# Filler matmuls in the GLA intra-chunk scores and a new issue order for the sample-output matmuls on the tensor engine

A Trainium2 kernel in raw Bass, reviewed for correctness before it was run.

## The reference

~~~python
import math
import jax, jax.numpy as jnp
from jax import lax
import numpy as np
D_MODEL = 1024
BATCH = 1
SEQ = 512
DEPTH = 2
DEC_BATCH = 8
DEC_SEQ = 1
PAST_LEN = 512
PAGE_SIZE = 128
M_HEADS = 4
M_HEAD_DIM = 128
G_HEADS = 4
G_KEY_DIM = 64
G_VAL_DIM = 128
G_GATE_RANK = 16
G_GATE_TAU = 16.0
A_HEADS = 8
A_QK_DIM = 64
A_V_DIM = 128
CHUNK = 64
Q_BLOCK = 128
FFN_HIDDEN = 2816
CONV_WIDTH = 3
NORM_EPS = 1e-6
N_REC_LAYERS = (DEPTH + 1) // 2
N_ATT_LAYERS = DEPTH // 2
M_W = M_HEADS * M_HEAD_DIM
GK_W = G_HEADS * G_KEY_DIM
GV_W = G_HEADS * G_VAL_DIM
REC_IN_SIZES = (M_W, M_W, M_W, M_W, M_HEADS, M_HEADS, GK_W, GK_W, GV_W, GV_W, G_GATE_RANK)
REC_IN_W = sum(REC_IN_SIZES)
REC_OUT_W = M_W + GV_W
A_QK_W = A_HEADS * 2 * A_QK_DIM
A_V_W = A_HEADS * A_V_DIM
ATT_IN_W = 2 * A_QK_W + A_V_W
kernel_name = 'hybrid_mlstm_gla_diffattn_convffn_step'
def rms_norm(x, gain):
    xf = x.astype(jnp.float32)
    y = xf * lax.rsqrt(jnp.mean(xf * xf, axis=-1, keepdims=True) + NORM_EPS)
    return (y * gain.astype(jnp.float32)).astype(x.dtype)
def _to_chunks(a, L):
    B, T, H = a.shape[:3]
    a = a.reshape((B, T // L, L, H) + a.shape[3:])
    return jnp.moveaxis(a, (1, 3), (0, 2))
def _from_chunks(a):
    a = jnp.moveaxis(a, (0, 2), (1, 3))
    return a.reshape((a.shape[0], a.shape[1] * a.shape[2]) + a.shape[3:])
def mlstm_chunkwise(q, k, v, i_pre, f_pre, c0, n0, m0):
    f32 = jnp.float32
    T = q.shape[1]
    L = CHUNK if T % CHUNK == 0 else T
    mask = jnp.tril(jnp.ones((L, L), dtype=bool))
    xs = (_to_chunks(q.astype(f32), L), _to_chunks(k.astype(f32), L), _to_chunks(v.astype(f32), L),
          _to_chunks(i_pre.astype(f32), L), _to_chunks(jax.nn.log_sigmoid(f_pre.astype(f32)), L))
    def step(carry, chunk):
        c, n, m = carry
        qc, kc, vc, ic, lfc = chunk
        b = jnp.cumsum(lfc, axis=-1)
        inter = b + m[..., None]
        intra = jnp.where(mask, b[..., :, None] - b[..., None, :] + ic[..., None, :], -jnp.inf)
        m_t = jnp.maximum(inter, jnp.max(intra, axis=-1))
        w_inter = jnp.exp(inter - m_t)
        s = jnp.einsum('bhtd,bhsd->bhts', qc, kc) * jnp.exp(intra - m_t[..., None])
        num = w_inter[..., None] * jnp.einsum('bhvk,bhtk->bhtv', c, qc) + jnp.einsum('bhts,bhsv->bhtv', s, vc)
        den = w_inter * jnp.einsum('bhk,bhtk->bht', n, qc) + jnp.sum(s, axis=-1)
        h = num / jnp.maximum(jnp.abs(den), jnp.exp(-m_t))[..., None]
        m_new = m_t[..., -1]
        w_end = jnp.exp(b[..., -1:] - b + ic - m_new[..., None])
        decay = jnp.exp(b[..., -1] + m - m_new)
        c_new = decay[..., None, None] * c + jnp.einsum('bhs,bhsv,bhsk->bhvk', w_end, vc, kc)
        n_new = decay[..., None] * n + jnp.einsum('bhs,bhsk->bhk', w_end, kc)
        return (c_new, n_new, m_new), h
    (c, n, m), hs = lax.scan(step, (c0.astype(f32), n0.astype(f32), m0.astype(f32)), xs)
    return _from_chunks(hs), c, n, m
def gla_chunked(q, k, v, log_a, s0):
    f32 = jnp.float32
    T = q.shape[1]
    L = CHUNK if T % CHUNK == 0 else T
    mask = jnp.tril(jnp.ones((L, L), dtype=bool))[:, :, None]
    xs = (_to_chunks(q.astype(f32), L), _to_chunks(k.astype(f32), L), _to_chunks(v.astype(f32), L),
          _to_chunks(log_a.astype(f32), L))
    def step(s, chunk):
        qc, kc, vc, lac = chunk
        bc = jnp.cumsum(lac, axis=2)
        o_inter = jnp.einsum('bhtk,bhkv->bhtv', qc * jnp.exp(bc), s)
        decay = jnp.exp(jnp.where(mask, bc[:, :, :, None, :] - bc[:, :, None, :, :], -jnp.inf))
        a = jnp.einsum('bhtk,bhsk,bhtsk->bhts', qc, kc, decay)
        o = o_inter + jnp.einsum('bhts,bhsv->bhtv', a, vc)
        b_end = bc[:, :, -1]
        s_new = jnp.exp(b_end)[..., None] * s + jnp.einsum('bhsk,bhsv->bhkv', kc * jnp.exp(b_end[:, :, None, :] - bc), vc)
        return s_new, o
    s, os_ = lax.scan(step, s0.astype(f32), xs)
    return _from_chunks(os_), s
def rec_mixer(h, w_in, b_mgate, w_gate_up, b_gate, m_norm_g, g_norm_g, w_out, c0, n0, m0, s0):
    B, T, _ = h.shape
    f32 = jnp.float32
    idx = np.cumsum(REC_IN_SIZES)[:-1].tolist()
    mq, mk, mv, mo, mi, mf, gq, gk, gv, gg, glr = jnp.split(h @ w_in, idx, axis=-1)
    heads = lambda a, nh: a.reshape(B, T, nh, -1)
    mi = mi + b_mgate[:M_HEADS]
    mf = mf + b_mgate[M_HEADS:]
    hm, c, n, m = mlstm_chunkwise(heads(mq, M_HEADS), heads(mk, M_HEADS) * M_HEAD_DIM ** -0.5,
                                  heads(mv, M_HEADS), mi, mf, c0, n0, m0)
    hm = rms_norm(hm, m_norm_g) * jax.nn.sigmoid(heads(mo, M_HEADS).astype(f32))
    log_a = jax.nn.log_sigmoid((glr @ w_gate_up + b_gate).astype(f32)) / G_GATE_TAU
    hg, s = gla_chunked(heads(gq, G_HEADS) * G_KEY_DIM ** -0.5, heads(gk, G_HEADS), heads(gv, G_HEADS),
                        heads(log_a, G_HEADS), s0)
    hg = rms_norm(hg, g_norm_g) * jax.nn.silu(heads(gg, G_HEADS).astype(f32))
    mix = jnp.concatenate([hm.reshape(B, T, M_W), hg.reshape(B, T, GV_W)], axis=-1).astype(h.dtype)
    return mix @ w_out, c, n, m, s
def att_project(h, w_in, q_g, k_g):
    B, T, _ = h.shape
    q, k, v = jnp.split(h @ w_in, [A_QK_W, 2 * A_QK_W], axis=-1)
    q = rms_norm(q.reshape(B, T, A_HEADS, 2, A_QK_DIM), q_g)
    k = rms_norm(k.reshape(B, T, A_HEADS, 2, A_QK_DIM), k_g)
    return q, k, v.reshape(B, T, A_HEADS, A_V_DIM)
def diff_attend(q, k, v, q_pos, k_pos, lam):
    s = jnp.einsum('bqhcd,bkhcd->bchqk', q, k).astype(jnp.float32) * A_QK_DIM ** -0.5
    s = jnp.where(q_pos[:, None] >= k_pos[None, :], s, -jnp.inf)
    p = jax.nn.softmax(s, axis=-1)
    a = p[:, 0] - lam * p[:, 1]
    return jnp.einsum('bhqk,bkhv->bqhv', a, v.astype(jnp.float32))
def prompt_diff_attention(q, k, v, lam):
    B, T = q.shape[:2]
    qb_len = Q_BLOCK if T % Q_BLOCK == 0 else T
    nb = T // qb_len
    qb = jnp.moveaxis(q.reshape((B, nb, qb_len) + q.shape[2:]), 1, 0)
    pos = jnp.arange(T).reshape(nb, qb_len)
    k_pos = jnp.arange(T)
    out = lax.map(lambda a: diff_attend(a[0], k, v, a[1], k_pos, lam), (qb, pos))
    return jnp.moveaxis(out, 0, 1).reshape(B, T, A_HEADS, A_V_DIM)
def att_output(a, lam_init, out_g, w_out):
    B, T = a.shape[:2]
    o = rms_norm(a, out_g) * (1.0 - lam_init)
    return o.reshape(B, T, A_V_W).astype(w_out.dtype) @ w_out
def conv_ffn(h, w_up, w_gate, conv_w, conv_b, w_down, buf):
    T = h.shape[1]
    u = h @ w_up
    g = h @ w_gate
    up = jnp.concatenate([buf.astype(u.dtype), u], axis=1)
    c = conv_b
    for j in range(CONV_WIDTH):
        c = c + conv_w[j] * up[:, j:j + T]
    y = (jax.nn.gelu(c) * g) @ w_down
    return y, up[:, -(CONV_WIDTH - 1):]
def setup_inputs(seed: int = 0) -> dict:
    key = jax.random.key(seed)
    keys = iter(jax.random.split(key, 48))
    def nrm(shape, scale):
        return jax.random.normal(next(keys), shape, jnp.float32) * scale
    def gain(shape):
        return 1.0 + nrm(shape, 0.02)
    n_pages = PAST_LEN // PAGE_SIZE
    n_pool = (DEC_BATCH * n_pages * 5) // 4
    page_table = jax.random.permutation(next(keys), n_pool)[: DEC_BATCH * n_pages]
    page_table = page_table.reshape(DEC_BATCH, n_pages).astype(jnp.int32)
    f_bias = jnp.linspace(3.0, 6.0, M_HEADS, dtype=jnp.float32)
    return {
        'x_prompt': nrm((BATCH, SEQ, D_MODEL), 1.0),
        'x_sample': nrm((DEC_BATCH, DEC_SEQ, D_MODEL), 1.0),
        'state_mlstm_C': nrm((N_REC_LAYERS, DEC_BATCH, M_HEADS, M_HEAD_DIM, M_HEAD_DIM), 1.0),
        'state_mlstm_n': nrm((N_REC_LAYERS, DEC_BATCH, M_HEADS, M_HEAD_DIM), 1.0),
        'state_mlstm_m': nrm((N_REC_LAYERS, DEC_BATCH, M_HEADS), 1.0),
        'state_gla_S': nrm((N_REC_LAYERS, DEC_BATCH, G_HEADS, G_KEY_DIM, G_VAL_DIM), 0.5),
        'state_ffn_conv': nrm((DEPTH, DEC_BATCH, CONV_WIDTH - 1, FFN_HIDDEN), 1.0),
        'cache_k': nrm((N_ATT_LAYERS, n_pool, PAGE_SIZE, A_HEADS, 2 * A_QK_DIM), 1.0),
        'cache_v': nrm((N_ATT_LAYERS, n_pool, PAGE_SIZE, A_HEADS, A_V_DIM), 1.0),
        'page_table': page_table,
        'norm_mix_g': gain((DEPTH, D_MODEL)),
        'norm_ffn_g': gain((DEPTH, D_MODEL)),
        'rec_w_in': nrm((N_REC_LAYERS, D_MODEL, REC_IN_W), D_MODEL ** -0.5),
        'rec_b_mgate': jnp.concatenate([nrm((N_REC_LAYERS, M_HEADS), 0.1),
                                        f_bias + nrm((N_REC_LAYERS, M_HEADS), 0.1)], axis=-1),
        'rec_w_gate_up': nrm((N_REC_LAYERS, G_GATE_RANK, GK_W), G_GATE_RANK ** -0.5),
        'rec_b_gate': nrm((N_REC_LAYERS, GK_W), 0.1),
        'rec_m_norm_g': gain((N_REC_LAYERS, M_HEAD_DIM)),
        'rec_g_norm_g': gain((N_REC_LAYERS, G_VAL_DIM)),
        'rec_w_out': nrm((N_REC_LAYERS, REC_OUT_W, D_MODEL), REC_OUT_W ** -0.5),
        'att_w_in': nrm((N_ATT_LAYERS, D_MODEL, ATT_IN_W), D_MODEL ** -0.5),
        'att_q_norm_g': gain((N_ATT_LAYERS, A_QK_DIM)),
        'att_k_norm_g': gain((N_ATT_LAYERS, A_QK_DIM)),
        'att_lambda_q1': nrm((N_ATT_LAYERS, A_QK_DIM), 0.1),
        'att_lambda_k1': nrm((N_ATT_LAYERS, A_QK_DIM), 0.1),
        'att_lambda_q2': nrm((N_ATT_LAYERS, A_QK_DIM), 0.1),
        'att_lambda_k2': nrm((N_ATT_LAYERS, A_QK_DIM), 0.1),
        'att_out_norm_g': gain((N_ATT_LAYERS, A_V_DIM)),
        'att_w_out': nrm((N_ATT_LAYERS, A_V_W, D_MODEL), A_V_W ** -0.5),
        'ffn_w_up': nrm((DEPTH, D_MODEL, FFN_HIDDEN), D_MODEL ** -0.5),
        'ffn_w_gate': nrm((DEPTH, D_MODEL, FFN_HIDDEN), D_MODEL ** -0.5),
        'ffn_conv_w': nrm((DEPTH, CONV_WIDTH, FFN_HIDDEN), CONV_WIDTH ** -0.5),
        'ffn_conv_b': nrm((DEPTH, FFN_HIDDEN), 0.02),
        'ffn_w_down': nrm((DEPTH, FFN_HIDDEN, D_MODEL), FFN_HIDDEN ** -0.5),
    }
def reference(x_prompt, x_sample, state_mlstm_C, state_mlstm_n, state_mlstm_m, state_gla_S, state_ffn_conv,
              cache_k, cache_v, page_table, norm_mix_g, norm_ffn_g, rec_w_in, rec_b_mgate, rec_w_gate_up,
              rec_b_gate, rec_m_norm_g, rec_g_norm_g, rec_w_out, att_w_in, att_q_norm_g, att_k_norm_g,
              att_lambda_q1, att_lambda_k1, att_lambda_q2, att_lambda_k2, att_out_norm_g, att_w_out,
              ffn_w_up, ffn_w_gate, ffn_conv_w, ffn_conv_b, ffn_w_down):
    f32 = jnp.float32
    yp, ys = x_prompt, x_sample
    bp_, db_ = x_prompt.shape[0], x_sample.shape[0]
    t_new = x_sample.shape[1]
    n_pages = page_table.shape[1]
    past = n_pages * PAGE_SIZE
    c_p, c_s, n_p, n_s, m_p, m_s, s_p, s_s = [], [], [], [], [], [], [], []
    k_p, k_s, v_p, v_s, f_p, f_s = [], [], [], [], [], []
    for layer in range(DEPTH):
        j = layer // 2
        hp = rms_norm(yp, norm_mix_g[layer])
        hs = rms_norm(ys, norm_mix_g[layer])
        if layer % 2 == 0:
            w = (rec_w_in[j], rec_b_mgate[j], rec_w_gate_up[j], rec_b_gate[j],
                 rec_m_norm_g[j], rec_g_norm_g[j], rec_w_out[j])
            op, c, n, m, s = rec_mixer(hp, *w,
                                       jnp.zeros((bp_, M_HEADS, M_HEAD_DIM, M_HEAD_DIM), f32),
                                       jnp.zeros((bp_, M_HEADS, M_HEAD_DIM), f32),
                                       jnp.zeros((bp_, M_HEADS), f32),
                                       jnp.zeros((bp_, G_HEADS, G_KEY_DIM, G_VAL_DIM), f32))
            c_p.append(c); n_p.append(n); m_p.append(m); s_p.append(s)
            os_, c, n, m, s = rec_mixer(hs, *w, state_mlstm_C[j], state_mlstm_n[j], state_mlstm_m[j], state_gla_S[j])
            c_s.append(c); n_s.append(n); m_s.append(m); s_s.append(s)
        else:
            lam_init = 0.8 - 0.6 * math.exp(-0.3 * layer)
            lam = (jnp.exp(jnp.sum(att_lambda_q1[j].astype(f32) * att_lambda_k1[j].astype(f32)))
                   - jnp.exp(jnp.sum(att_lambda_q2[j].astype(f32) * att_lambda_k2[j].astype(f32))) + lam_init)
            qp, kp, vp = att_project(hp, att_w_in[j], att_q_norm_g[j], att_k_norm_g[j])
            ap = prompt_diff_attention(qp, kp, vp, lam)
            qs, ks, vs = att_project(hs, att_w_in[j], att_q_norm_g[j], att_k_norm_g[j])
            past_k = cache_k[j, page_table].reshape(db_, past, A_HEADS, 2, A_QK_DIM).astype(ks.dtype)
            past_v = cache_v[j, page_table].reshape(db_, past, A_HEADS, A_V_DIM).astype(vs.dtype)
            kk = jnp.concatenate([past_k, ks], axis=1)
            vv = jnp.concatenate([past_v, vs], axis=1)
            as_ = diff_attend(qs, kk, vv, past + jnp.arange(t_new), jnp.arange(past + t_new), lam)
            op = att_output(ap, lam_init, att_out_norm_g[j], att_w_out[j])
            os_ = att_output(as_, lam_init, att_out_norm_g[j], att_w_out[j])
            k_p.append(kp.reshape(kp.shape[:3] + (2 * A_QK_DIM,))); v_p.append(vp)
            k_s.append(ks.reshape(ks.shape[:3] + (2 * A_QK_DIM,))); v_s.append(vs)
        yp = yp + op.astype(yp.dtype)
        ys = ys + os_.astype(ys.dtype)
        fw = (ffn_w_up[layer], ffn_w_gate[layer], ffn_conv_w[layer], ffn_conv_b[layer], ffn_w_down[layer])
        fp, bufp = conv_ffn(rms_norm(yp, norm_ffn_g[layer]), *fw,
                            jnp.zeros((bp_, CONV_WIDTH - 1, FFN_HIDDEN), yp.dtype))
        fs, bufs = conv_ffn(rms_norm(ys, norm_ffn_g[layer]), *fw, state_ffn_conv[layer])
        f_p.append(bufp); f_s.append(bufs)
        yp = yp + fp.astype(yp.dtype)
        ys = ys + fs.astype(ys.dtype)
    return (yp, ys,
            jnp.stack(c_p), jnp.stack(c_s), jnp.stack(n_p), jnp.stack(n_s), jnp.stack(m_p), jnp.stack(m_s),
            jnp.stack(s_p), jnp.stack(s_s),
            jnp.stack(k_p), jnp.stack(k_s), jnp.stack(v_p), jnp.stack(v_s),
            jnp.stack(f_p), jnp.stack(f_s))
_drawn_inputs = setup_inputs
def setup_inputs(seed=0):
    import zlib
    import numpy as np
    out = dict(_drawn_inputs(seed))
    spreads = {}
    factors = {'rec_m_norm_g': 5.813,
     'rec_g_norm_g': 5.55,
     'att_q_norm_g': 6.846,
     'att_k_norm_g': 3.492,
     'att_lambda_k2': 4.949,
     'att_out_norm_g': 6.357,
     'ffn_conv_b': 3.654}
    for name, (base, spread) in spreads.items():
        noise = np.random.default_rng([zlib.crc32(name.encode()), seed]).standard_normal(out[name].shape)
        drawn = base * np.exp(spread * noise) if base else spread * noise
        out[name] = __import__('jax').numpy.asarray(drawn.astype(out[name].dtype))
    for name, factor in factors.items():
        out[name] = (out[name] * factor).astype(out[name].dtype)
    return out
~~~

## The kernel before

This version passed the check below.

Parts that the change does not touch are left out, as marked.

~~~python
import math
from contextlib import ExitStack
import concourse.bass as bass
import numpy as np
from concourse import mybir
P = 128
D_MODEL, T, B = 1024, 512, 8
NT = T + B
HALF = NT // 2
KT = D_MODEL // P
M_HEADS, G_PAIRS, A_HEADS, A_QK = 4, 2, 8, 64
G_KEY = 64
FFN = 2816
FT = FFN // P
KD = FT // 2
PAGE, PAGES, POOL = 128, 4, 40
EPS = 1e-6
LC_M = 128
NC_M = T // LC_M
LC_G = 128
NC_G = T // LC_G
BLK, WIDE = 32, 64
FAR, NEAR = (64, 32), (16, 8, 4, 2)
LEVELS = FAR + NEAR
LAM_INIT = 0.8 - 0.6 * math.exp(-0.3)
NEG = -1e30
S_REC_IN = 29
S_OUT = 8
S_FFN = 2 * FT
S_DOWN = 16
RAW = 4
PHASES = [("rec_in", S_REC_IN, KT), ("rec_out", S_OUT, KT), ("ffn0", S_FFN, KT), ("down0", S_DOWN, KD),
          ("att_q", A_HEADS, KT), ("att_kv", 2 * A_HEADS, KT), ("att_out", S_OUT, KT), ("ffn1", S_FFN, KT), ("down1", S_DOWN, KD)]
FIRST_SLABS = [28, 0, 4, 8, 12]
HEAD_SLABS = [[13, 1, 5, 9, 24, 25], [14, 2, 6, 10, 26, 27], [15, 3, 7, 11, 16, 17], [18, 19, 20, 21, 22, 23]]
REC_TILES = FIRST_SLABS + sum(HEAD_SLABS, [])
PER_HEAD = len(HEAD_SLABS[0])
FIRST = {}
# ... lines 39 to 42 left out
N_SLABS = _n
PARAMS = [("g_mix0", KT), ("g_ffn0", KT), ("g_mix1", KT), ("g_ffn1", KT),
# ... lines 45 to 48 left out
CONSTS = [("ident", P), ("ones", P)]
CONSTS_REC = [("causal_T", P), ("ones_lo", P), ("ones_hi", P), ("near", (len(NEAR) + 2) * WIDE),
              ("reset_m", T), ("w_gate_up", G_PAIRS * P)]
CONSTS_ATT = [("causal", P), ("ones_half", P)]
# ... lines 53 to 66 left out
def build(nc, a):
    F32, F32R, I32 = mybir.dt.float32, mybir.dt.float32r, mybir.dt.int32
    ALU, ACT, AX = mybir.AluOpType, mybir.ActivationFunctionType, mybir.AxisListType
    V, S, G, TE = nc.vector, nc.scalar, nc.gpsimd, nc.tensor
    ds = bass.ds
    ctx = ExitStack()
    with ctx:
        END = 229344
# ... lines 75 to 81 left out
        def sem(name):
            return ctx.enter_context(nc.semaphore(name))
# ... lines 84 to 228 left out
        ps = ctx.enter_context(nc.psum_tensor("ps", [P, 8, 512], F32))
# ... lines 230 to 232 left out
        LATE_BANK = (0, 4, 2, 6, 0, 2, 4, 6)
# ... lines 234 to 244 left out
        IDENT, ONES = c_("ident"), c_("ones")
        F_OUT = FIRST["rec_out"]
# ... lines 247 to 385 left out
                for i in range(2):
                    for c in range(2):
                        sp.dma_start(o_rows[16 * b0 + 2 * i + c:16 * b1:4, :], own[:, i, c, 0:P]).then_inc(past_in, 16)
            def sample_pages(h, slabs_):
                for j in range(PAGES):
                    load_page("cache_k", k_pages, k_in, h + 1, j, (oneD, f"mul{j}") if isinstance(h, int) else (aD, f"mul{j}", h))
                for s in range(2):
                    slabs_(s)
                for j in range(PAGES):
                    load_page("cache_v", v_pages, v_in, h + 1, j, (aP, "pv", h))
                store_past(h, aA, h)
            sample_pages(0, lambda u: load_slab("att_kv", KT, 0, 8 + u))
            with sp.Fori(0, (A_HEADS - 2) // 2) as i:
                for w in range(2):
                    sample_pages(2 * i + (1 + w), lambda u: load_slab("att_kv", KT, i, 10 + 2 * w + u))
            wait(sp, zD, "mul3")
            load_past(0, B - 1)
            store_past(B - 1, zA, 0)
            load_past(B - 1, B)
            load_slab("att_kv", KT, 0, 22)
            load_slab("att_kv", KT, 0, 23)
            load_phase("ffn1", (0, S_FFN // 4))
            load_phase("down1", (0, S_DOWN // 4))
        @block.tensor
        def _(pe):
            def multiply(name, hi, lo, i, s, bank, k_at, ks, first, last, ready=None, w_at=0, signal=True, free=None):
                f = FIRST[name]
                buf = (f + s) % 2
                pe.wait_ge(lo_split, 4 * i + (f + s + 1))
                if is_a_wait(4 * i + (f + s - 3)):
                    pe.wait_ge(drained, 4 * i + (f + s - 3))
                for k in range(ks):
                    if ready is not None:
                        pe.wait_ge(*ready(w_at + k))
                    w = slice((w_at + k) * P, (w_at + k + 1) * P)
                    for h in range(2):
                        for w_part, m_part in ((w_hi, hi), (w_hi, lo), (w_lo, hi)):
                            start = first and k == 0 and w_part is w_hi and m_part is hi
                            stop = last and k == ks - 1 and w_part is w_lo
                            ins = TE.matmul(half(bank, h), w_part[:, buf, w],
                                            m_part[:, k_at + k, h * HALF:(h + 1) * HALF], start=start, stop=stop)
                    if free is not None and k < ks - 1:
                        ins.then_inc(free, 1)
                if signal:
                    ins.then_inc(slab_done, 1)
            def first_slab(name, r, bank):
                ready = lambda k: (x_lo, KT * (r - 1) + k + 1)
                multiply(name, h_hi, h_lo, 0, 0, 0, 0, KT - 1, True, False, ready, signal=False)
                pe.wait_ge(summed, KT * r + KT - 1)
                for g in range(2):
                    ins = TE.matmul(half(bank, g), ONES, ssum[:, g * HALF:(g + 1) * HALF], start=True, stop=True)
                ins.then_inc(sP.sem, 1)
                multiply(name, h_hi, h_lo, 0, 0, 0, KT - 1, 1, False, True, ready, w_at=KT - 1)
            def project(name, n, done=0, hi=h_hi, lo=h_lo, last_tiles=None, rooted=None):
                def group(i, slabs=4):
                    for s in range(slabs):
                        if not (isinstance(i, int) and 4 * i + s < done):
                            if rooted is not None and isinstance(i, int) and 4 * i + s == done + 1:
                                wait(pe, sA, "rms", rooted)
                            multiply(name, hi, lo, i, s, 2 * s, 0, KT, True, True,
                                     free=last_tiles if isinstance(i, int) and 4 * i + s == n - 1 else None)
                groups = n // 4
                group(0)
                if groups > 2:
                    with pe.Fori(1, groups) as i:
                        group(i)
                elif groups == 2:
                    group(1)
                if n % 4:
                    group(groups, n % 4)
            def down(name, layer):
                with pe.Fori(0, S_DOWN // 4) as i:
                    for s in range(4):
                        wait(pe, fD, "lo", layer * FT + (KD * (s % 2 + 1) - 1))
                        multiply(name, a_hi, a_lo, i, s, 4 * (s // 2), KD * (s % 2), KD, s % 2 == 0, s % 2 == 1)
            def slab_part(n, buf, ks, bank, hi=h_hi, lo=h_lo):
                if ks[0] == 0:
                    pe.wait_ge(lo_split, n + 1)
                for k in ks:
                    w = slice(k * P, (k + 1) * P)
                    for g in range(2):
                        for w_part, m_part in ((w_hi, hi), (w_hi, lo), (w_lo, hi)):
                            ins = TE.matmul(half(bank, g), w_part[:, buf, w], m_part[:, k, g * HALF:(g + 1) * HALF],
                                            start=k == 0 and w_part is w_hi and m_part is hi,
                                            stop=k == KT - 1 and w_part is w_lo)
                if KT - 1 in ks:
                    ins.then_inc(slab_done, 1)
                return ins
            def norm(bank):
                pe.wait_ge(summed, KT - 1)
                for h in range(2):
                    TE.matmul(half(bank, h), ONES, ssum[:, h * HALF:(h + 1) * HALF], start=True, stop=False)
                pe.wait_ge(squared, KT)
                for h in range(2):
                    ins = TE.matmul(half(bank, h), ONES, sq[:, (KT - 1) % 2, h * HALF:(h + 1) * HALF], start=False, stop=True)
                ins.then_inc(nP.sem, 1)
            pe.wait_ge(par_in, 32)
            norm(6)
            for n in range(len(FIRST_SLABS)):
                if n == 4:
                    pe.wait_ge(drained, 3)
                    wait(pe, gtD, "a")
                    for c in range(NC_M):
                        ins = TE.transpose(ps[:, 5, 4 * c:4 * c + 4], a_row[0:4, c * P:(c + 1) * P], IDENT[0:4, 0:4])
                    ins.then_inc(gtP.sem, 1)
                multiply("rec_in", h_hi, h_lo, 0, n, 2 * (n % 4), 0, KT, True, True,
                         (lambda k: (nD.sem, nD.at(f"lo{k}"))) if n == 0 else None)
            def decay_up(p):
                for n in range(2):
                    ins = TE.matmul(half(6 * p, n), c_("w_gate_up")[64:80, p * P:(p + 1) * P],
                                    gates[64:80, n * HALF:(n + 1) * HALF], start=True, stop=True)
                ins.then_inc(lP.sem, 1)
            def v_chunks(p):
                for hh in range(2):
                    for c in range(NC_G):
                        ins = TE.transpose(ps[:, hh, c * P:(c + 1) * P], z[:, 20 + 2 * p + hh, c * P:(c + 1) * P], IDENT)
                ins.then_inc(vP.sem, 1)
            for h in range(M_HEADS):
                q, k, v = z[:, h, :], z[:, 4 + h, :], z[:, 8 + h, :]
                first = len(FIRST_SLABS) + PER_HEAD * h
                def part(j, k0=0, k1=KT):
                    n = first + j
                    if k0 == 0:
                        pe.wait_ge(drained, n)
                    slab_part(n, n % 2, range(k0, k1), 2)
                if h == 0:
                    pe.wait_ge(drained, len(FIRST_SLABS))
                    wait(pe, gtA, "acol")
                else:
                    wait(pe, mA, "abs", h - 1)
                for c in range(NC_M):
                    t = slice(c * P, (c + 1) * P)
                    ins = TE.matmul(ps[:, 7, t], k[:, t], q[:, t], start=True, stop=True)
                ins.then_inc(mP.sem, 1)
                part(0)
                if h:
                    wait(pe, mA, "rms", h - 1)
                for bank, rows in ((5, v), (4, k)):
                    for c in range(NC_M):
                        ins = TE.transpose(ps[:, bank, c * P:(c + 1) * P], rows[:, c * P:(c + 1) * P], IDENT)
                    ins.then_inc(mP.sem, 1)
                part(1)
                wait(pe, mD, "p", h)
                for c in range(NC_M):
                    t = slice(c * P, (c + 1) * P)
                    if c:
                        wait(pe, mD, f"cn{c - 1}", h)
                    TE.matmul(ps[:, 6, t], v_tok[:, c, :], e_mat[:, c, :], start=True, stop=c == 0)
                    ins = TE.matmul(ps[:, 7, t], ONES, e_mat[:, c, :], start=True, stop=c == 0) if c == 0 else None
                    if c:
                        TE.matmul(ps[:, 6, t], c_n[:, 0:P], q_w[:, t], start=False, stop=True)
                        TE.matmul(ps[:, 7, t], ONES, e_mat[:, c, :], start=True, stop=False)
                        ins = TE.matmul(ps[:, 7, t], c_n[:, P:2 * P], q_w[:, t], start=False, stop=True)
                    ins.then_inc(mP.sem, 1)
# ... lines 540 to 546 left out
                wait(pe, mD, "nq", h)
                TE.matmul(ps[:, 6, 0:B], ONES, nq[:, :], start=True, stop=True).then_inc(mP.sem, 1)
                part(4)
                wait(pe, mA, "sq", h)
                wait(pe, mD, "kv", h)
                for n in range(2):
                    ins = TE.matmul(half(4, n), ONES, sq[:, 0, n * HALF:(n + 1) * HALF], start=True, stop=True)
                ins.then_inc(mP.sem, 1)
                if h < M_HEADS - 1:
                    part(5)
            decay_up(1)
            pe.wait_ge(drained, S_REC_IN - 1)
            slab_part(S_REC_IN - 1, (S_REC_IN - 1) % 2, range(KT // 2), 2).then_inc(early_free, 1)
            wait(pe, lD, "z0")
            wait(pe, lA, "abs0")
            v_chunks(0)
            slab_part(S_REC_IN - 1, (S_REC_IN - 1) % 2, range(KT // 2, KT), 2)
            def early(m, bank, step=1):
                n = F_OUT + m // 2
                pe.wait_ge(lo_split, n + 1)
                for t, (w_part, m_part) in enumerate(((w_hi, h_hi), (w_lo, h_hi), (w_hi, h_lo))):
                    if m == 0 and t == 2:
                        wait(pe, hD, "lo")
                    for k in range(KT // 2):
                        w = slice((m % 2 * 4 + k) * P, (m % 2 * 4 + k + 1) * P)
                        for g in range(2):
                            ins = TE.matmul(ps[:, bank + step * g, 0:HALF], w_part[:, n % 2, w],
                                            m_part[:, k, g * HALF:(g + 1) * HALF], start=t == 0 and k == 0,
                                            stop=t == 2 and k == KT // 2 - 1)
                ins.then_inc(slab_done if m % 2 else early_done, 1)
            def late(c, ks):
                n = F_OUT + S_OUT // 2 + c // 2
                if ks[0] == 0:
                    pe.wait_ge(lo_split, n + 1)
                    if c >= 4:
                        pe.wait_ge(drained, F_OUT + (1, 3, 3, 4)[c - 4])
                for k in ks:
                    w = slice((c % 2 * 4 + k) * P, (c % 2 * 4 + k + 1) * P)
                    for g in range(2):
                        for w_part, m_part in ((w_hi, h_hi), (w_hi, h_lo), (w_lo, h_hi)):
                            ins = TE.matmul(half(LATE_BANK[c], g), w_part[:, n % 2, w],
                                            m_part[:, 4 + k, g * HALF:(g + 1) * HALF],
                                            start=k == 0 and w_part is w_hi and m_part is h_hi,
                                            stop=k == KT // 2 - 1 and w_part is w_lo)
                    if c == S_OUT - 1 and k < KT // 2 - 1:
                        ins.then_inc(tile_free, 1)
                if KT // 2 - 1 in ks:
                    ins.then_inc(slab_done if c % 2 else late_done, 1)
            def sums_of(bank, hh):
                for n in range(2):
                    ins = TE.matmul(half(bank, n), ONES, sq[:, hh, n * HALF:(n + 1) * HALF], start=True, stop=True)
                ins.then_inc(oP.sem, 1)
            def near_levels(p, levels, at_bank):
                for c in range(NC_G):
                    for n, lv in enumerate(levels):
                        for hh in range(2):
                            r = slice(64 * hh, 64 * hh + 64)
                            for blk in range(LC_G // WIDE):
                                t = slice(c * LC_G + blk * WIDE, c * LC_G + (blk + 1) * WIDE)
                                o = slice(blk * WIDE, (blk + 1) * WIDE)
                                w = slice((n * NC_G + c) * WIDE, (n * NC_G + c + 1) * WIDE)
                                key = z[r, 18 + p, t] if lv >= len(LEVELS) else lev[r, lv, t]
                                ins = TE.matmul(ps[o, at_bank + hh, w], key, lev[r, lv, t], start=True, stop=True)
                ins.then_inc(gP.sem, 1)
            wait(pe, hA, "hi")
            wait(pe, vA, "vt")
            early(0, 0)
            pe.wait_ge(drained, S_REC_IN)
            wait(pe, lD, "z1")
            wait(pe, lA, "abs1")
            early(1, 2, 5)
            def within(p):
                wait(pe, dD, "qk_near", p)
                wait(pe, dA, "same", p)
                if p:
                    wait(pe, oA, "rms1", p - 1)
                else:
                    wait(pe, mA, "rms", M_HEADS - 1)
                near_levels(p, (2, 3), 3)
                near_levels(p, (4, 5), 5)
                wait(pe, dD, "qk_far", p)
                wait(pe, rD, "m5" if p else "m0")
                for c in range(NC_G):
                    for hh in range(2):
                        r = slice(64 * hh, 64 * hh + 64)
                        at_ = c * LC_G
                        TE.matmul(ps[0:64, hh, at_ + 64:at_ + 128], lev[r, 0, at_:at_ + 64], lev[r, 0, at_ + 64:at_ + 128],
                                  start=True, stop=True)
                        for b_ in (0, 64):
                            s_, t_ = at_ + b_, at_ + b_ + BLK
                            ins = TE.matmul(ps[b_:b_ + BLK, hh, t_:t_ + BLK], lev[r, 1, s_:s_ + BLK], lev[r, 1, t_:t_ + BLK],
                                            start=True, stop=True)
                ins.then_inc(gP.sem, 1)
                wait(pe, dD, "kd", p)
                if p:
                    wait(pe, oD, "tp0", p - 1)
                else:
                    wait(pe, rD, "m1")
                for c in range(NC_G):
                    ins = TE.transpose(ps[:, 7, c * P:(c + 1) * P], g_kd[:, c * P:(c + 1) * P], IDENT)
                ins.then_inc(gP.sem, 1)
                wait(pe, gD, "n8", p)
                near_levels(p, (6, 7), 3)
            def chunk_states(p):
                wait(pe, gA, "kdt", p)
                wait(pe, vA, "vt", p)
                if p:
                    wait(pe, oD, "tp1", p - 1)
                for c in range(NC_G):
                    for hh in range(2):
                        r = slice(64 * hh, 64 * hh + 64)
                        ins = TE.matmul(ps[r, 2, c * P:(c + 1) * P], g_kdt[:, c, r], g_vt[:, hh, c, :], start=True, stop=True)
                ins.then_inc(gP.sem, 1)
            def chunk_outputs(p):
                wait(pe, gA, "diag", p)
                wait(pe, dD, "qd", p)
                wait(pe, gD, "s3", p)
                for hh, bank in ((0, 7), (1, 2)):
                    for c in range(NC_G):
                        t = slice(c * P, (c + 1) * P)
                        TE.matmul(ps[:, bank, t], g_vt[:, hh, c, :], g_att[:, hh, c, :], start=c == 0, stop=False)
                for c in range(1, NC_G):
                    t = slice(c * P, (c + 1) * P)
                    for hh, bank in ((0, 7), (1, 2)):
                        r = slice(64 * hh, 64 * hh + 64)
                        ins = TE.matmul(ps[:, bank, t], g_s[r, c - 1, :], g_qd[r, t], start=False, stop=c == NC_G - 1)
                ins.then_inc(gP.sem, 1)
            def sample_outputs(p):
                wait(pe, gD, "n0", p)
                wait(pe, gD, "ss", p)
                for hh in range(2):
                    r = slice(64 * hh, 64 * hh + 64)
                    for b in range(B):
                        ins = TE.matmul(ps[:, 5 + hh, 384 + b:385 + b], g_ss[r, b, :], z[r, 16 + p, T + b:T + b + 1],
                                        start=True, stop=True)
                ins.then_inc(gP.sem, 1)
            def out_sums(p):
                wait(pe, oA, "sq0", p)
                wait(pe, rD, "m6" if p else "m3")
                sums_of(3, 0)
                wait(pe, oA, "sq1", p)
                sums_of(5, 1)
            within(0)
            wait(pe, gD, "n2", 0)
            early(2, 5)
            chunk_states(0)
            wait(pe, gD, "n0", 0)
            early(3, 3)
            chunk_outputs(0)
            wait(pe, gA, "far", 0)
            v_chunks(1)
            wait(pe, rD, "m2")
            sample_outputs(0)
            wait(pe, vA, "vt", 1)
            early(4, 0)
            out_sums(0)
            wait(pe, rD, "m4")
            early(5, 0)
            within(1)
            wait(pe, gD, "n2", 1)
            early(6, 5)
            chunk_states(1)
            chunk_outputs(1)
            wait(pe, rD, "m6")
            sample_outputs(1)
            out_sums(1)
            wait(pe, gA, "far", 1)
            early(7, 0)
            wait(pe, rD, "m7")
            wait(pe, oD, "lo1", 0)
            late(0, range(2))
            wait(pe, oA, "rms1", 1)
            late(1, range(2))
            for k in range(2):
                wait(pe, oD, f"lo{k}", 1)
                for c in range(2):
                    late(c, range(2 + k, 3 + k))
            for c in range(2, S_OUT):
                late(c, range(KT // 2))
            pe.wait_ge(drained, FIRST["ffn0"] - 1)
            first_slab("ffn0", 1, 4)
            project("ffn0", S_FFN, done=1, rooted=0)
            down("down0", 0)
            first_slab("att_q", 2, 6)
            project("att_q", A_HEADS, done=1, rooted=1)
            pe.wait_ge(catt_in, 16)
            HALVES = c_("ones_half")
            def sums(bank, n, steps):
                for g in range(2):
                    ins = TE.matmul(half(bank, g), HALVES, sq3[:, n, g * HALF:(g + 1) * HALF], start=True, stop=True)
                ins.then_inc(steps.sem, 1)
            def v_rows(steps):
                for c in range(4):
                    ins = TE.transpose(ps[:, 0, c * P:(c + 1) * P], vn[:, c * P:(c + 1) * P], IDENT)
                ins.then_inc(steps.sem, 1)
            slab = FIRST["att_kv"]
            pe.wait_ge(drained, FIRST["att_q"] + 5)
            pe.wait_ge(n_low, KT)
            slab_part(slab, slab % 2, range(KT // 2), 0, n_hi, n_lo)
            pe.wait_ge(drained, slab)
            wait(pe, lamD, "prod")
            TE.matmul(ps[:, 5, 0:2], ONES[0:64, :], lam[0:64, 0:2], start=True, stop=True).then_inc(lamP.sem, 1)
            wait(pe, bA, "sqs")
            TE.matmul(ps[:, 6, 0:64], HALVES, qs_r[:, :, :].rearrange("p h b -> p (h b)"), start=True,
                      stop=True).then_inc(bP.sem, 1)
            slab_part(slab, slab % 2, range(KT // 2, KT), 0, n_hi, n_lo)
            wait(pe, bD, "qs")
            wait(pe, lamA, "exp")
            TE.transpose(ps[0:64, 5, 0:P], qs[:, :, :].rearrange("p h b -> p (h b)"), IDENT).then_inc(bP.sem, 1)
            wait(pe, bA, "sqq")
            sums(2, 0, bP)
# ... lines 758 to 763 left out
            def score_rows(u, i, bank, steps):
                for c in range(2):
                    g = slice(64 * c, 64 * c + 64)
                    ins = TE.matmul(ps[:, bank + c, 0:(i + 1) * P], qn[g, u, i * P:(i + 1) * P],
                                    kn[g, u, 0:(i + 1) * P], start=True, stop=False)
# ... lines 769 to 771 left out
            def turned_rows(i, steps):
                for c in range(i + 1):
                    ins = TE.transpose(ps[:, 4, c * P:(c + 1) * P], a_att[:, i % 2, c * P:(c + 1) * P], IDENT)
                ins.then_inc(steps.sem, 1)
            def value_sums(u, i, steps):
# ... lines 777 to 780 left out
            def turned_scores(steps):
                for j in range(PAGES):
                    ins = TE.transpose(ps[0:16, 6, j * P:(j + 1) * P], s_sc[:, j, :], IDENT)
                ins.then_inc(steps.sem, 1)
            def page_values(h, steps):
# ... lines 786 to 791 left out
            def head(h, u, first=False):
# ... lines 793 to 857 left out
                wait(pe, aD, "dmx", h)
                TE.matmul(ps[:, 7, 0:16], ONES[0:16, :], s_dm[0:16, :], start=True, stop=True).then_inc(aP.sem, 1)
                wait(pe, aA, "ex3", h)
                sums(2, 1, aP)
                wait(pe, aA, "sqo", h)
                TE.matmul(ps[:, 4, :], ONES, sq3[:, 2, 0:T], start=True, stop=True).then_inc(aP.sem, 1)
                wait(pe, aA, "se", h)
                page_values(h, aP)
                wait(pe, aD, "ls", h)
                wait(pe, aA, "ro", h)
                TE.matmul(ps[:, 4, 0:16], ONES, s_sum[:, :], start=True, stop=True).then_inc(aP.sem, 1)
            head(0, 0, first=True)
            with pe.Fori(0, (A_HEADS - 2) // 2) as i:
                for u in range(2):
                    head(2 * i + (1 + u), 1 - u)
            H = A_HEADS - 1
            f_out = FIRST["att_out"]
            def out_terms(s, g, ks, terms):
                for k in ks:
                    w = slice(k * P, (k + 1) * P)
                    for t in terms:
                        w_part, m_part = ((w_hi, n_hi), (w_lo, n_hi), (w_hi, n_lo))[t]
# ... lines 880 to 901 left out
            wait(pe, zD, "dmx")
            TE.matmul(ps[:, 7, 0:16], ONES[0:16, :], s_dm[0:16, :], start=True, stop=True).then_inc(zP.sem, 1)
            wait(pe, zA, "att1")
            value_sums(1, 1, zP)
# ... lines 906 to 912 left out
            wait(pe, zD, "ls")
            TE.matmul(ps[:, 3, 0:16], ONES, s_sum[:, :], start=True, stop=True).then_inc(zP.sem, 1)
            value_sums(1, 2, zP)
            wait(pe, tG, "new1")
            TE.matmul(ps[:, 1, 0:P], ONES, s_new[:, :], start=True, stop=True).then_inc(tP.sem, 1)
            wait(pe, eA, "hi1")
            pe.wait_ge(lo_split, f_out + 2)
# ... lines 920 to 923 left out
            wait(pe, zA, "sqo")
            TE.matmul(ps[:, 4, :], ONES, sq3[:, 2, 0:T], start=True, stop=True).then_inc(zP.sem, 1)
            out_terms(1, 0, range(4, KT - 1), (0, 1))
            pe.wait_ge(past_in, 8 * 16)
            wait(pe, zA, "orow")
            TE.transpose(ps[:, 6, 0:P], o_rows[:, :], IDENT).then_inc(tP.sem, 1)
            wait(pe, eD, "lo1")
            for s in range(2):
                out_terms(s, 0, range(KT - 1), (2,))
            wait(pe, tA, "sq")
            TE.matmul(ps[:, 7, 2 * P:2 * P + 64], ONES, s_r2[:, 0, :], start=True, stop=True).then_inc(tP.sem, 1)
            wait(pe, eD, "lo2")
            for s in range(2):
# ... lines 937 to 968 left out
        def _(act):
            LN_EXP = "natural_log_exp_and_others"
# ... lines 971 to 1118 left out
            TAU = 1.0 / 16.0
# ... lines 1120 to 1151 left out
            def far_scores(p):
                wait(act, gP, "far", p)
                wait(act, zG, "att")
                far = ps[:, 0:2, :].rearrange("p h (c t) -> p h c t", t=LC_G)
                for r, t in ((slice(0, 64), slice(64, 128)), (slice(0, 32), slice(32, 64)), (slice(64, 96), slice(96, 128))):
                    ins = S.copy(g_att[r, :, :, t], far[r, :, :, t])
                ins.then_inc(gA.sem, 1)
                wait(act, gP, "kdt", p)
                S.copy(g_kdt[:, :, :].rearrange("p c v -> p (c v)"), ps[:, 7, :]).then_inc(gA.sem, 1)
            def near_scores(p):
                wait(act, gD, "n0", p)
                for blk in range(4):
                    r = slice(blk * BLK, (blk + 1) * BLK)
                    ins = S.copy(g_att[r, :, :, r].rearrange("p h c t -> p (h c) t"),
                                 g_near[r, :, :, (blk % 2) * BLK:(blk % 2 + 1) * BLK].rearrange("p h c t -> p (h c) t"))
                ins.then_inc(gA.sem, 1)
            Q_SCALE = float(G_KEY) ** -0.5
# ... lines 1169 to 1252 left out
            F_KV = FIRST["att_kv"]
            act.wait_ge(drained, F_KV)
            S.activation(qs_r[:, :, :], zq[:, :, T:NT], ACT.Square).then_inc(bA.sem, 1)
            act.wait_ge(catt_in, 16)
            S.copy(ident_r, IDENT)
            S.copy(mask_r, c_("causal")).then_inc(bA.sem, 1)
            wait(act, bP, "sqs")
# ... lines 1260 to 1335 left out
            H = A_HEADS - 1
# ... lines 1337 to 1389 left out
        def _(dve):
# ... lines 1391 to 1525 left out
            for c in range(1, NC_M):
                t = slice(c * P, (c + 1) * P)
                V.tensor_scalar(r_inter[:, t], r_intra[:, t], m_run[:, c * P - 1:c * P], None, ALU.add).then_inc(gtD.sem, 1)
            V.tensor_tensor(r_s[:, 0:B], r_s[:, 0:B], m_out[:, 1:1 + B], ALU.subtract).then_inc(gtD.sem, 1)
# ... lines 1530 to 1534 left out
            K_SCALE = float(P) ** -0.5
# ... lines 1536 to 1552 left out
            for h in range(M_HEADS):
# ... lines 1554 to 1565 left out
                for c in range(NC_M):
                    end = e_mat[:, c, P - 1:P]
                    V.tensor_scalar(v_end[:, c, 0, :], v_tok[:, c, :], end, K_SCALE, ALU.mult, ALU.mult)
                    ins = V.tensor_scalar(v_end[:, c, 1, :], ONES, end, K_SCALE, ALU.mult, ALU.mult)
                ins.then_inc(mD.sem, 1)
                wait(dve, mP, "scores", h)
# ... lines 1572 to 1673 left out
            def early_drain(m, bank, step=1):
# ... lines 1675 to 1680 left out
                else:
                    for g in range(2):
                        t = slice(g * HALF, (g + 1) * HALF)
                        ins = V.tensor_tensor(x[:, m, t], x[:, m, t], ps[:, bank + step * g, 0:HALF], ALU.add)
                ins.then_inc(rD.sem, 1)
# ... lines 1686 to 1817 left out
            dve.wait_ge(catt_in, 16)
            def at_(t, h, w=slice(0, NT)):
                return t[:, h, w] if isinstance(h, int) else t[:, ds(h, 1), w].rearrange("p o t -> p (o t)")
            wait(dve, bA, "rqs")
# ... lines 1822 to 1833 left out
            def row_weights(k, pe_steps, steps, r):
                b = k % 2
                w = slice(0, (k + 1) * P)
                V.reciprocal(rs[:, b, :], sm[:, b, :]).then_inc(steps.sem, 1)
                wait(dve, steps, f"r{k}", r)
# ... lines 1839 to 1853 left out
            def spread_least(steps):
                V.tensor_scalar(s_dm[0:16, :], IDENT[0:16, 0:16], s_m[0:16, :], None, ALU.mult).then_inc(steps.sem, 1)
            def page_shift(steps):
                V.tensor_tensor(s_sc[:, :, :], s_sc[:, :, :], cols_(ps[:, 7, 0:16], PAGES), ALU.subtract).then_inc(steps.sem, 1)
            def page_sums(steps):
                V.tensor_reduce(s_sum[:, :], s_sc[:, :, :].rearrange("p j k -> p k j"), AX.X, ALU.add).then_inc(steps.sem, 1)
            def mixed(h, steps):
                V.scalar_tensor_tensor(out=at_(zq, h, slice(0, T)), in0=ps[:, 5, :], scalar=g_o2[:, :], in1=rs3[:, 2, 0:T],
                                       op0=ALU.mult, op1=ALU.mult).then_inc(steps.sem, 1)
            def first_rows():
# ... lines 1864 to 1930 left out
            def head(h, u, i, h0):
# ... lines 1932 to 1951 left out
                V.scalar_tensor_tensor(out=kn[:, 1 - u, :], in0=kraw[:, :], scalar=p_("g_k"), in1=rs3[:, 1, :],
                                       op0=ALU.mult, op1=ALU.mult).then_inc(aD.sem, 1)
                V.tensor_copy(at_(m_all, h, slice(0, 16)), ps[:, 7, 0:16]).then_inc(aD.sem, 1)
                wait(dve, aA, "ro", h)
                mixed(h, aD)
                wait(dve, aP, "sum", h)
                V.tensor_copy(at_(l_all, h, slice(0, 16)), ps[:, 4, 0:16]).then_inc(aD.sem, 1)
            head(0, 0, 0, 0)
            with dve.Fori(0, (A_HEADS - 2) // 2) as i:
                for w in range(2):
                    head(2 * i + (1 + w), 1 - w, i, 1 + w)
            H = A_HEADS - 1
# ... lines 1964 to 2051 left out
        def _(pool):
# ... lines 2053 to 2155 left out
            def head(h, u, first=False, last=False):
                def query_row(b, to):
                    one = slice(b, b + 1) if isinstance(b, int) else ds(b, 1)
                    pool.dma_start(qb[:, to, :].rearrange("p (h k) -> p h k", k=P),
                                   a["q_rows"][:, one, :].rearrange("h o k -> o h k").to_broadcast([P, A_HEADS, P]))\
# ... lines 2161 to 2172 left out
                else:
                    wait(pool, aD, "kn", h - 1)
                one_head = slice(h, h + 1) if isinstance(h, int) else ds(h, 1)
                G.tensor_copy(ks[:, one_head, :], kn[:, u:u + 1, T:NT]).then_inc(aG.sem, 1)
                pool.dma_start(a["o_k"][:, one_head, :], kn[:, u:u + 1, :]).then_inc(kn_out, 16)
# ... lines 2178 to 2192 left out
            for c in range(2):
                g = slice(64 * c, 64 * c + 64)
                G.tensor_tensor(s_new[g, :].rearrange("p (b h c) -> p b h c", b=B, c=2)[:, :, :, c],
                                qs[g, :, :].rearrange("p h b -> p b h"), ks[g, :, :].rearrange("p h b -> p b h"),
# ... lines 2197 to 2230 left out
def constants():
# ... lines 2232 to 2241 left out
    rec = {"causal_T": causal_t, "ones_lo": np.tile(lo, (P, 1)), "ones_hi": np.tile(~lo, (P, 1)),
           "near": np.concatenate(near, axis=1),
           "reset_m": np.tile(t % LC_M != 0, (P, 1))}
# ... lines 2245 to 2248 left out
def kernel(**inputs):
# ... lines 2250 to 2302 left out
    for n, t in arrays.items():
        aps[n] = nc.dram_tensor(f"in_{n}", t.shape, mybir.dt.from_np(t.dtype), kind="ExternalInput").ap()
    for n, shape in outs.items():
        aps[n] = nc.dram_tensor(f"out_{n}", shape, mybir.dt.float32, kind="ExternalOutput").ap()
    aps["rows"] = nc.dram_tensor("rows", (M_HEADS, 2, B, P), mybir.dt.float32, kind="Internal").ap()
    aps["q_rows"] = nc.dram_tensor("q_rows", (A_HEADS, B, P), mybir.dt.float32, kind="Internal").ap()
    aps["v_rows"] = nc.dram_tensor("v_rows", (2 * G_PAIRS, B, P), mybir.dt.float32, kind="Internal").ap()
    aps["gate_rows"] = nc.dram_tensor("gate_rows", (3, M_HEADS, T), mybir.dt.float32, kind="Internal").ap()
    aps["gate_s"] = nc.dram_tensor("gate_s", (M_HEADS, 3 * B), mybir.dt.float32, kind="Internal").ap()
    aps["past"] = nc.dram_tensor("past", (B, P, 2 * P), mybir.dt.float32, kind="Internal").ap()
# ... lines 2313 to 2330 left out
~~~

## The change

The change aims to keep the tensor engine's clock warm through the GLA stage, where it idles while the vector engine prepares the decayed keys and queries. A helper `keep_busy(n)` issues matmuls of two constant tiles into columns 384 to 511 of PSUM bank 7, whose result nobody reads. Ten go before the wait for the far-level operands of the first pair, and two before each odd chunk of the far scores. `sample_outputs` now alternates the two heads of a pair, so that consecutive small matmuls use different row halves of the array and different banks.

~~~diff
--- before.py
+++ after.py
@@ -457,8 +457,11 @@
                 with pe.Fori(0, S_DOWN // 4) as i:
                     for s in range(4):
                         wait(pe, fD, "lo", layer * FT + (KD * (s % 2 + 1) - 1))
                         multiply(name, a_hi, a_lo, i, s, 4 * (s // 2), KD * (s % 2), KD, s % 2 == 0, s % 2 == 1)
+            def keep_busy(n):
+                for _ in range(n):
+                    TE.matmul(ps[:, 7, 3 * P:4 * P], ONES, IDENT, start=True, stop=True)
             def slab_part(n, buf, ks, bank, hi=h_hi, lo=h_lo):
                 if ks[0] == 0:
                     pe.wait_ge(lo_split, n + 1)
                 for k in ks:
@@ -623,11 +626,15 @@
                 else:
                     wait(pe, mA, "rms", M_HEADS - 1)
                 near_levels(p, (2, 3), 3)
                 near_levels(p, (4, 5), 5)
+                if p == 0:
+                    keep_busy(10)
                 wait(pe, dD, "qk_far", p)
                 wait(pe, rD, "m5" if p else "m0")
                 for c in range(NC_G):
+                    if c % 2:
+                        keep_busy(2)
                     for hh in range(2):
                         r = slice(64 * hh, 64 * hh + 64)
                         at_ = c * LC_G
                         TE.matmul(ps[0:64, hh, at_ + 64:at_ + 128], lev[r, 0, at_:at_ + 64], lev[r, 0, at_ + 64:at_ + 128],
@@ -673,11 +680,11 @@
                 ins.then_inc(gP.sem, 1)
             def sample_outputs(p):
                 wait(pe, gD, "n0", p)
                 wait(pe, gD, "ss", p)
-                for hh in range(2):
-                    r = slice(64 * hh, 64 * hh + 64)
-                    for b in range(B):
+                for b in range(B):
+                    for hh in range(2):
+                        r = slice(64 * hh, 64 * hh + 64)
                         ins = TE.matmul(ps[:, 5 + hh, 384 + b:385 + b], g_ss[r, b, :], z[r, 16 + p, T + b:T + b + 1],
                                         start=True, stop=True)
                 ins.then_inc(gP.sem, 1)
             def out_sums(p):
~~~

## The check

The check is the build for the chip, then a run in the instruction-level simulator with its race detector on. The run must end, and the outputs must be finite and agree with the reference within bounds. The ways it can end:

A. it passes
B. a data race: two accesses to the same memory (SBUF, PSUM or DRAM) that nothing orders, a PSUM bank conflict among them
C. a semaphore race: a wait that different increments can meet, or an increment or clear that is not ordered with a wait and can change what the wait sees
D. deadlock or hang: instructions wait on each other for ever, whether the build finds the cycle, the simulator stops, or the run times out
E. NaN or inf turns up in an output or on the way
F. wrong values: finite, but they differ from the reference by more than the check allows
G. a read of memory that was never written or still holds another tile's data, or an access out of bounds
H. the build refuses the kernel: no space, an operand or instruction that the hardware rules do not allow, or a check of the builder such as low-precision accumulation
I. the chip stops the program with an error

## The review, before the run

**Bank 7 during `within(0)`: the place that deserves the least trust.**
- The fillers write `ps[:, 7, 3 * P:4 * P]`, which is all four quadrants of bank 7.
- Just before `within(0)`, PE runs `early(1, 2, 5)`. It writes `ps[:, bank + step * g, 0:HALF]`, that is bank 2 and bank 7, columns 0 to 259.
- The vector engine later reads this in `early_drain` through `ps[:, bank + step * g, 0:HALF]` and raises `rD`.
- PE waits for that read by name at `wait(pe, rD, "m1")`. That wait stands after the far loop, just before the `g_kd` transposes into bank 7.
- All 14 fillers of pair 0 come earlier. Ten precede even the wait for `m0`; the other four sit in the far loop at c = 1 and c = 3, after `m0` but before `m1`.

Columns 384–511 do not overlap 0–259, so no value is lost. `start=True` clears only written-bits, and the group of `early(1)` is already closed. The bank is shared all the same. The Trainium skill's PSUM page says that a TensorE write and a VectorE read in one bank and quadrant collide even on disjoint columns.

The existing code guards by bank too. `wait(pe, rD, "m2")` stands before `sample_outputs(0)`, which writes columns 384–391 of banks 5 and 6, while `early(2, 5)` used only columns 0–259 there.

**Could another wait already cover `m1`?**
- `within(0)` first waits for `qk_near`, `same` and the last head's `rms`. Only `qk_near` is a vector-engine step that could imply the drain. It would have to follow both drains in the vector program.
- That part of the program is not shown. PE waits for `qk_far`, then `m0`, then `kd`, then `m1`, which suggests that the drains come among or after those steps.
- The `lD z1` and `lA abs1` waits cover only the earlier `decay_up(1)` contents of banks 6 and 7.

**Bank 7 during `within(1)`.**
- `chunk_outputs(0)` fills bank 7 for hh = 0 over all 512 columns.
- The far-loop fillers overwrite columns 384–511 before `wait(pe, oD, "tp0", p - 1)`.
- `out_sums(0)` waits for `sq0`, and `within(1)` waits for `rms1` and `m5`. Safety needs the vector engine's `tp0` to precede its `m5`, which no shown line proves. If it does not, the bytes themselves overlap and data is lost.

**Checked and found safe.**
- Semaphore counts: `keep_busy` increments nothing and does not rebind the caller's `ins`. The far loop's final `ins` is still its last real matmul, so `gP` counts are unchanged.
- `sample_outputs` still issues 16 matmuls and ends with b = 7, hh = 1. One increment follows, and sources, destinations and waits are the same.
- Alternating heads sends row halves 0–63 and 64–127 to banks 5 and 6 respectively, so different row tiles do not share a bank.
- Operands: `ONES` and `IDENT` come from the same constants helper, are loaded long before and are not rewritten. Shapes are [128,128] by [128,128] into 128 fp32 columns of one bank, which is legal.
- Open groups: near scores use banks 3–6 and far scores banks 0–1. No group is open in bank 7 when a filler clears its bits. The next bank 7 users start their own groups.
- Uninitialised reads and numerics: the filler result is finite and never read. The later transposes and outputs overwrite those columns.
- Deadlock: no wait is added, so PE only takes longer.

The doubt that remains is the order of the vector engine's drains relative to `qk_near` and `m5`.

Chances: A 0.29, B 0.63, C 0.01, D 0.01, E 0.01, F 0.02, G 0.01, H 0.01, I 0.01.

Forecast: B.

## The result

The version failed with a data race.

~~~text
PsumBankConflict: PSUM bank conflict (core 0): DVE READ(ps) and the earlier PE WRITE(ps) both use PSUM bank 7, partitions 0-31, and nothing orders them: the earlier instruction is PE instruction #1665 and engine DVE is only synchronized with PE instructions through #1592. Two engines may not access one 2048-byte PSUM bank within the same 32-partition quadrant at the same time, reads included and whether or not their bytes overlap (here partitions 0-127 on PE and 0-127 on DVE): the bank is one single-ported RAM per partition and the hardware does not arbitrate. On trn2 the NEFF runs to completion and NRT reports TRAINIUM_NC_ERROR_TYPE_PSUM_COLLISION (NRT_EXEC_COMPLETED_WITH_ERR, code 1004), a colliding read can return corrupted data and a colliding Activation or DVE write is mostly dropped; measured for every pairing of a PE write, an Activation read or write and a DVE read or write in one block, clean across quadrants and across banks. Order the two with a semaphore wait, or put them on different banks. (neuron-cc's scheduler fences such pairs, in a pass concourse does not run; Tile serializes the accesses to each PSUM bank.)
Prior Instruction I-2899 :  PE Matmult out=[dt.float32@ps_set+3968:[[4096, 128], [1, 128]]] in=[dt.float32@cst_50_set:[[256, 128], [1, 128]], dt.float32@cst_50_set+128:[[256, 128], [1, 128]]] start_tensor_calc=True stop_tensor_calc=True tile_size=(128, 128) tile_position=(0, 0) 
Current Instruction I-8666 : DVE TensorTensor out=[dt.float32@x_49_set+780:[[4160, 128], [1, 260]]] in=[dt.float32@x_49_set+780:[[4160, 128], [1, 260]], dt.float32@ps_set+3584:[[4096, 128], [1, 260]]] op=AluOpType.add  update:S[early_dve]++1
~~~

## The repair

A later version passed the same check. Against the failing version:

~~~diff
--- before.py
+++ after.py
@@ -452,21 +452,21 @@
                 elif groups == 2:
                     group(1)
                 if n % 4:
                     group(groups, n % 4)
             def down(name, layer):
                 with pe.Fori(0, S_DOWN // 4) as i:
                     for s in range(4):
                         wait(pe, fD, "lo", layer * FT + (KD * (s % 2 + 1) - 1))
                         multiply(name, a_hi, a_lo, i, s, 4 * (s // 2), KD * (s % 2), KD, s % 2 == 0, s % 2 == 1)
-            def keep_busy(n):
+            def keep_busy(n, bank):
                 for _ in range(n):
-                    TE.matmul(ps[:, 7, 3 * P:4 * P], ONES, IDENT, start=True, stop=True)
+                    TE.matmul(ps[:, bank, 3 * P:4 * P], ONES, IDENT, start=True, stop=True)
             def slab_part(n, buf, ks, bank, hi=h_hi, lo=h_lo):
                 if ks[0] == 0:
                     pe.wait_ge(lo_split, n + 1)
                 for k in ks:
                     w = slice(k * P, (k + 1) * P)
                     for g in range(2):
                         for w_part, m_part in ((w_hi, hi), (w_hi, lo), (w_lo, hi)):
                             ins = TE.matmul(half(bank, g), w_part[:, buf, w], m_part[:, k, g * HALF:(g + 1) * HALF],
                                             start=k == 0 and w_part is w_hi and m_part is hi,
@@ -620,26 +620,26 @@
             early(1, 2, 5)
             def within(p):
                 wait(pe, dD, "qk_near", p)
                 wait(pe, dA, "same", p)
                 if p:
                     wait(pe, oA, "rms1", p - 1)
                 else:
                     wait(pe, mA, "rms", M_HEADS - 1)
                 near_levels(p, (2, 3), 3)
+                if p == 0:
+                    keep_busy(10, 5)
                 near_levels(p, (4, 5), 5)
-                if p == 0:
-                    keep_busy(10)
                 wait(pe, dD, "qk_far", p)
                 wait(pe, rD, "m5" if p else "m0")
                 for c in range(NC_G):
-                    if c % 2:
-                        keep_busy(2)
+                    if c == NC_G - 1:
+                        keep_busy(4, 0)
                     for hh in range(2):
                         r = slice(64 * hh, 64 * hh + 64)
                         at_ = c * LC_G
                         TE.matmul(ps[0:64, hh, at_ + 64:at_ + 128], lev[r, 0, at_:at_ + 64], lev[r, 0, at_ + 64:at_ + 128],
                                   start=True, stop=True)
                         for b_ in (0, 64):
                             s_, t_ = at_ + b_, at_ + b_ + BLK
                             ins = TE.matmul(ps[b_:b_ + BLK, hh, t_:t_ + BLK], lev[r, 1, s_:s_ + BLK], lev[r, 1, t_:t_ + BLK],
                                             start=True, stop=True)
~~~

## Why

**The pair in the message.** The PE write goes to `ps_set+3968`. With 512 columns per bank that is 7·512 + 384, so it is bank 7 from column 384 on, 128 columns wide. That is the target of `TE.matmul(ps[:, 7, 3 * P:4 * P], ONES, IDENT, start=True, stop=True)`.

The DVE instruction reads 260 columns from `ps_set+3584`, the start of bank 7, and adds them to `x_49_set+780`. NT is 520, so 780 = 520 + 260: output tile m = 1, second half. This is the g = 1 instruction of the drain that belongs to `early(1, 2, 5)`, where `bank + step * g` is 2 + 5 = 7. It also carries the increment, `S[early_dve]++1`, which matches `ins.then_inc(rD.sem, 1)`.

**The order of events.** PE writes banks 2 and 7 in `early(1, 2, 5)` and enters `within(0)`. Its only waits there before the ten fillers are `qk_near`, `same` and the last head's `rms`. It then issues 64 near-level matmuls and `keep_busy(10)` into bank 7.

The wait that says bank 7 has been drained, `wait(pe, rD, "m1")`, stands further down, in front of the `g_kd` transposes. In this run the filler named in the message came first and the drain later, and DVE was synchronized with PE only through #1592. Columns 384–511 and 0–259 do not overlap, but the conflict is judged by bank and quadrant.

**Which filler.** #1665 is 73 after #1592. If #1592 ends `early(1, 2, 5)`, the 64 near matmuls come next and #1665 is one of the first ten fillers. The fillers at c = 1 would be at least 81 after it (64 + 10 + 6 far matmuls before them). How waits are numbered is not shown, so the exact filler is open.

**The repair.** `keep_busy(n, bank)` takes the bank as an argument.
- The ten now go to bank 5, just before `near_levels(p, (4, 5), 5)`, which writes that bank with no further wait. The ownership those matmuls already relied on covers the fillers. The move matters too: after that call, the fillers would overwrite near scores in columns 384–511.
- The other four go to bank 0, after the `m5`/`m0` wait that frees it for the far scores. They come before the c = 3 matmuls, so every region of those columns that `far_scores` copies is rewritten. Scores of chunks 0–2 lie in columns 0–383, and their groups are closed.

This is a cure: no filler is left ahead of the wait that releases its bank's earlier contents, as far as the printed code and the passing run show. The checker is not merely avoided. Collecting the four fillers at the last chunk does not seem needed for safety, since two at c = 1 would also precede the c = 3 writes (not run).

The reordered `sample_outputs` is not in the repair diff and is in the version that passed, so it has no part in the fault. Keeping bank 7 and moving the `m1` wait ahead of all fillers should also order the pair, at the price of waiting sooner (not run).

**Not settled.** The run stopped at the first conflict. The bank 7 fillers at c = 1 and c = 3 of pair 0 stand before `m1` too. Those of pair 1 stand before `wait(pe, oD, "tp0", p - 1)`. Whether either would have been reported is not shown.

## On a chip

The fault can strike there when the filler and the drain overlap in time. The Trainium skill's PSUM page reports that a TensorE write against a VectorE read in one bank and quadrant raised the collision error on every execute of a campaign built to overlap them, disjoint columns included, and that colliding reads mostly return wrong data. Here that data would be added into the residual `x`; how often the two meet on silicon is not shown.

## The review in hindsight

The forecast was right, and so was the place. The deciding step set the bank that `early(1, 2, 5)` fills against the position of its release: "That wait stands after the far loop, just before the `g_kd` transposes into bank 7." It then refused to accept disjoint columns as safety, judged by bank and quadrant, and used the existing `m2` guard before `sample_outputs(0)` as a sign that the code itself guards by bank.

The remaining doubt, whether `qk_near` already implied the drain, depended on a vector program that is left out. Reading the order of the PE waits as a hint was the best available, and the run agrees with it.

The pair 1 concern, `tp0` against `m5`, was put as conditional. The run neither confirms nor refutes it.

## What to carry to other kernels

A dummy matmul whose result nobody reads is still a PSUM write: it needs the same release of its bank, in the quadrants it writes, as a real one, even in columns no other instruction touches. When fillers are put into an existing stream, find every earlier access of another engine to the chosen bank, and the waits that cover them, and check that the filler stands after those waits. A place to look at first is a bank the engine is about to write anyway under waits already passed, before the real matmuls that overwrite those columns; check there too that no accumulation group is open in the bank, since a filler with `start=True` clears its written-bits.
